# A change to a kernel

A Trainium2 kernel in Tile. Each change is traced through the code before it is run; then its result is given, and at the end why.

## The inputs

From the reference program:

~~~python
D_MODEL = 1024
BATCH = 1
SEQ = 1024
DEPTH = 1
DEC_BATCH = 1
DEC_SEQ = 32
PAST_LEN = 128
CHUNK = 64
SSM_WIDTH = 256
SSM_GROUP = 16
SSM_GROUPS = SSM_WIDTH // SSM_GROUP
SSM_STATE = 64
SGU_WIDTH = 256
SGU_CHUNK = 128
SGU_GROUPS = 4
SGU_GROUP_DIM = SGU_WIDTH // SGU_GROUPS
SB_HEADS = 8
SB_HEAD_DIM = 64
SB_WIDTH = SB_HEADS * SB_HEAD_DIM
SB_BLOCK = 128
N_BRANCH = 3
FFN_HIDDEN = ((8 * D_MODEL + 3 * 256 - 1) // (3 * 256)) * 256
IN_WIDTH = SSM_WIDTH + 2 * SGU_WIDTH + 3 * SB_WIDTH + N_BRANCH * D_MODEL
IN_SPLITS = (SSM_WIDTH,
             SSM_WIDTH + SGU_WIDTH,
             SSM_WIDTH + 2 * SGU_WIDTH,
             SSM_WIDTH + 2 * SGU_WIDTH + SB_WIDTH,
             SSM_WIDTH + 2 * SGU_WIDTH + 2 * SB_WIDTH,
             SSM_WIDTH + 2 * SGU_WIDTH + 3 * SB_WIDTH)
EPS = 1e-6
kernel_name = "hybrid_stream_s5_gmlp_stickbreak_step"
~~~

The reference program's inputs, by name, type and shape:

~~~text
x_prompt: float32 [1, 1024, 1024]
x_sample: float32 [1, 32, 1024]
state_ssm_re: float32 [1, 1, 16, 64]
state_ssm_im: float32 [1, 1, 16, 64]
cache_sb_k: float32 [1, 1, 8, 128, 64]
cache_sb_v: float32 [1, 1, 8, 128, 64]
norm_mix: float32 [1, 1024]
w_in: float32 [1, 1024, 5376]
ssm_a_re: float32 [1, 16, 64]
ssm_a_im: float32 [1, 16, 64]
ssm_b_re: float32 [1, 16, 64, 16]
ssm_b_im: float32 [1, 16, 64, 16]
ssm_c_re: float32 [1, 16, 16, 64]
ssm_c_im: float32 [1, 16, 16, 64]
ssm_d: float32 [1, 256]
ssm_log_dt: float32 [1, 16]
ssm_w_glu: float32 [1, 256, 512]
sgu_norm: float32 [1, 256]
sgu_w: float32 [1, 4, 128, 128]
sgu_b: float32 [1, 4, 128]
w_branch_a: float32 [1, 256, 1024]
w_branch_b: float32 [1, 256, 1024]
w_branch_c: float32 [1, 512, 1024]
w_out: float32 [1, 1024, 1024]
norm_ffn: float32 [1, 1024]
w_gate_up: float32 [1, 1024, 5632]
w_down: float32 [1, 2816, 1024]
norm_final: float32 [1024]
~~~

## The kernel

This version passes the check below. Parts that the changes do not touch are left out, as marked.

~~~python
import math
from contextlib import ExitStack
import concourse.bass as bass
import concourse.tile as tile
from concourse import mybir
from concourse._compat import with_exitstack
from concourse.masks import make_identity
F32 = mybir.dt.float32
F32R = mybir.dt.float32r
BF16 = mybir.dt.bfloat16
I32 = mybir.dt.int32
AF = mybir.ActivationFunctionType
OP = mybir.AluOpType
TP, TS = 1024, 32
T = TP + TS
DM = 1024
KT = DM // 128
NA = 512
NB = T - NA
HALF = (NA, NB)
CHUNKS = ((0, 0, 512, 0), (1, 0, 272, 512), (1, 272, 272, 784))
BLOCKS = tuple((128 * b, 128, b // 4, 128 * (b % 4)) for b in range(8)) + ((1024, 32, 1, 512),)
# ... lines 23 to 25 left out
NP = 134
PI2 = 2.0 * math.pi
def dram_bcast(ap, n, off=0):
    return bass.AP(tensor=ap.tensor, offset=ap.offset + off, ap=[[0, 128], [1, n]])
# ... lines 30 to 37 left out
def trunk_kernel(ctx: ExitStack, tc: tile.TileContext,
# ... lines 39 to 45 left out
    v, g, s, pe, sp = nc.vector, nc.gpsimd, nc.scalar, nc.tensor, nc.sync
    PSUM, DRAM = bass.MemoryType.PSUM, bass.MemoryType.DRAM
    def pool(name, bufs=1, space=None):
        if space is DRAM:
            return tc.tile_pool(name=name, bufs=bufs, space=space)
        if space is not None:
            return tc.tile_pool(name=name, bufs=bufs, space=space, reuse_waits="tile")
        return tc.tile_pool(name=name, bufs=bufs, reuse_waits="tile")
    consts = ctx.enter_context(pool("consts"))
    dram = ctx.enter_context(pool("dram", 1, DRAM))
    rings = []
    hx = ctx.enter_context(pool("hx", 4))
    xp, xs = x_prompt[0], x_sample[0]
    win = w_in[0].rearrange("(k p) c -> p k c", p=128)
    def x_rows(b):
        return xp[128 * b:128 * b + 128] if b < 8 else xs
    q_d = [dram.tile([2, 2, 64, T], F32, name=f"q_d{i}") for i in range(4)]
    k_d = [dram.tile([2, 2, 64, T], F32, name=f"k_d{i}") for i in range(4)]
    v_d = [dram.tile([TP + 1, 128], F32, name=f"v_d{i}") for i in range(4)]
    dv_d = [dram.tile([128, 12, 2, 64], F32, name=f"dv_d{i}") for i in range(NH)]
    vs_d = dram.tile([32, 512], F32, name="vs_d")
    us_d = dram.tile([256, 8, NP], F32, name="us_d")
    ys_d = dram.tile([256, 8, NP], F32, name="ys_d")
    AHEAD = (7, 4)
# ... lines 70 to 76 stand in the diff
    v.tensor_copy(identb, ident)
    maskb = consts.tile([128, 128], BF16, name="maskb")
    v.memset(maskb, 0.0)
    g.affine_select(maskb, maskb, pattern=[[-1, 128]], base=0, channel_multiplier=1,
                    compare_op=OP.is_gt, fill=-1e30)
    def split_weights(src, hi=None, lo=None):
        wh = hi if hi is not None else rings[-1].tile([128, 1024], F32R, name="wh")
        wl = lo if lo is not None else rings[-1].tile([128, 1024], F32R, name="wl")
        raw = rings[-1].tile([128, 1024], F32, name="raw", bufs=2)
# ... lines 86 to 96 left out
    def fm_unit(src, c0):
        return [a.rearrange("p (k c) -> p k c", c=128) for a in split_weights(src[:, :, c0:c0 + 128])]
    def tm_units(src, c0):
        us = [split_weights(src[:, 4 * i:4 * i + 4, c0:c0 + 256]) for i in range(2)]
        return [[a.rearrange("p (k c) -> p k c", c=256) for a in u] for u in us]
    def tm_sample(ps, xt2, us):
        for k in range(KT):
            for e in range(2):
                pe.matmul(ps, xt2[:, k, :], us[k // 4][e][:, k % 4], start=(k == 0 and e == 0), stop=(k == KT - 1 and e == 1))
    def add_pair(dst, ps, tmp):
        s.activation(tmp, ps[32:64], AF.Copy)
        v.tensor_add(dst, ps[0:32], tmp)
    def tm_dense(ps, xt, off, rows, us):
        for k in range(KT):
            mm3(ps, xt[0][:, k, off:off + rows], xt[1][:, k, off:off + rows],
                us[k // 4][0][:, k % 4], us[k // 4][1][:, k % 4], k == 0, k == KT - 1)
    def mm3(ps, ah, al, bh, bl, start, stop):
        pe.matmul(ps, ah, bh, start=start, stop=False)
        pe.matmul(ps, ah, bl, start=False, stop=False)
        pe.matmul(ps, al, bh, start=False, stop=stop)
    def fm_dense(ps, unit, xt, o, n, k0=0, nk=KT):
# ... lines 118 to 124 left out
    def rstd_of(wk, ss, rows, more=EPS):
# ... lines 126 to 133 left out
        for _ in range(3):
# ... lines 135 to 137 left out
    def rms_rstd(wk, src, rows):
        ss = wk.tile([128, 1], F32, name="rs_ss", bufs=2)
# ... lines 140 to 149 stand in the diff
                k = 4 * q + e
                pe.transpose(pt[:, 128 * e:128 * e + rows], dst[:, 128 * k:128 * k + 128], ident[0:rows, 0:rows])
            pv = pt.rearrange("p (a b) -> p a b", b=128)[:, :, 0:rows]
            hi = hl[0][:, 4 * q:4 * q + 4, off:off + rows]
            s.activation(hi, pv, AF.Copy)
            lo = hl[1][:, 4 * q:4 * q + 4, off:off + rows]
            v.tensor_sub(lo, pv, hi.bitcast(F32))
# ... lines 157 to 172 stand in the diff
            return ps1.tile([128, 512], F32, name="p_" + tag, tag=tag)
        early = [True]
        turn_d = [0]
        def ps_dense():
            turn_d[0] += 1
            return ps_tile("av" if early[0] and turn_d[0] % 2 else "d")
        def ps_side():
            return ps_tile("t" if early[0] else "d")
        QS = sam.tile([128, 4, 128], F32, name="QS")
# ... lines 182 to 242 stand in the diff
        unit_next = []
        unit_depth = [1]
        def next_unit(c0):
            assert unit_order[unit_at[0]] == c0
            unit_at[0] += 1
            unit = unit_next.pop(0) if unit_next else fm_unit(win, c0)
# ... lines 249 to 251 left out
        def qk_dense(wk, kk, hp):
# ... lines 253 to 270 left out
            rest = []
            for which in (1, 0):
                unit = next_unit(768 + 512 * which + 128 * hp)
                dst = (q_d, k_d)[which][hp]
                for h, o, n, t0 in CHUNKS:
                    ps = ps_dense()[:, 0:n]
                    for i, c in enumerate(fm_steps(ps, unit, xn[h], o, n)):
                        yield c
                        if i in (3, 7) and rest and not which:
# ... lines 280 to 286 stand in the diff
                        s.activation(full, ps, AF.Copy)
                    v.tensor_sub(qe[:, 1, 0:n], full, qe[:, 0, 0:n].bitcast(F32))
                    for h2 in range(2):
                        sp.dma_start(dst[h2].rearrange("l d t -> d l t")[:, :, t0:t0 + n],
                                     qe[64 * h2:64 * h2 + 64, :, 0:n].bitcast(F32))
                    tc.cur_priority += SOONER
# ... lines 293 to 297 left out
                if which:
                    v.tensor_copy(KS[:, hp, 128:160], k32[:, TP:T])
                    rest = list(range(5))
        def sgu_consts(wk):
            WT = wk.tile([128, 4, 128], F32, name="WT")
            BB = wk.tile([128, 2, 128], F32, name="BB")
            gs = wk.tile([128, 256], F32, name="gs")
            sp.dma_start(gs, dram_bcast(sgu_norm, 256))
            sp.dma_start(WT, sgu_w[0].rearrange("g t s -> t g s"))
            for h2 in range(2):
# ... lines 308 to 314 stand in the diff
            s.activation(WT, pt.rearrange("p (a b) -> p a b", b=128), AF.Copy)
            g.affine_select(WT, WT, pattern=[[0, 4], [1, 128]], base=0, channel_multiplier=-1,
                            compare_op=OP.is_ge, fill=0.0)
            last = wk.tile([128, 1], F32, name="last")
            v.tensor_scalar(last, ident[:, 127:128], -1.0, None, op0=OP.add)
            held = []
            def load_values(i):
                va = vk.tile([128, 12, 64], F32, name="vda")
                vt = vk.tile([128, 12, 2, 64], F32R, name="vdt")
                for r0, tl in enumerate((va, vt[:, :, 0, :].bitcast(F32))):
                    src = v_d[i // 2][r0:r0 + TP, 64 * (i % 2):64 * (i % 2) + 64].rearrange("(b s) c -> s b c", s=128)
# ... lines 326 to 328 left out
            def differences():
                i, va, vt = held.pop()
                hi = vt[:, :, 0, :]
                vb = hi.bitcast(F32)
                v.tensor_sub(va[:, 0:8], va[:, 0:8], vb[:, 0:8])
                v.scalar_tensor_tensor(va[:, 8:12], vb[:, 8:12], last, va[:, 8:12], op0=OP.mult, op1=OP.add)
                s.activation(hi, va, AF.Copy)
# ... lines 336 to 341 stand in the diff
                vb = wk.tile([128, 256], F32, name="vb", bufs=2)
                if b == 8:
                    ps = ps_dense()[0:64, 0:256]
                    tm_sample(ps, xn2, us)
                    add_pair(vb[0:32], ps, wk.tile([32, 256], F32, name="jk", bufs=1))
                    s.activation(vb[0:32], vb[0:32], AF.Copy, accum_out=sm)
# ... lines 348 to 356 left out
                v.scalar_tensor_tensor(VN[0:rows, b], vb[0:rows], r, gs[0:rows], op0=OP.mult, op1=OP.mult)
                if b == 8:
                    sp.dma_start(sgu_v_s[0, 0], VN[0:32, 8])
                fill(1.5)
                if held:
# ... lines 362 to 378 stand in the diff
                    for c in range(4 if q < 2 else 1):
                        for h2 in range(2):
                            gi = 2 * ft + h2
                            if q < 2:
                                pe.matmul(pm[64 * h2:64 * h2 + 64, 128 * c:128 * c + 128],
                                          VN[:, 4 * q + c, 64 * gi:64 * gi + 64], WT[:, gi, :], start=True, stop=True)
                            else:
                                pe.matmul(pm[64 * h2:64 * h2 + 64, 0:32], VN[0:32, 8, 64 * gi:64 * gi + 64],
                                          WT[0:32, gi, 0:32], start=True, stop=True)
                    yt = wk.tile([128, 512], F32, name="yt", bufs=2)
                    if q < 2:
                        v.tensor_add(yt.rearrange("p (a b) -> p a b", b=128), pm.rearrange("p (a b) -> p a b", b=128),
                                     BB[:, ft, None, :].to_broadcast([128, 4, 128]))
# ... lines 392 to 435 stand in the diff
            v.tensor_copy(s0, sm[:, 2:4, :])
            are, aim, ld = [sm[:, n, :] for n in (0, 1, 4)]
            cnt = [5]
            def new():
                cnt[0] += 1
# ... lines 441 to 443 left out
            def exp(dst, src):
# ... lines 445 to 452 left out
                v.tensor_scalar(dst, rr, 1.0 / math.factorial(8), 1.0 / math.factorial(7), op0=OP.mult, op1=OP.add)
                for n in range(6, -1, -1):
# ... lines 455 to 461 stand in the diff
            v.tensor_mul(ang, aim, dt)
            v.tensor_scalar(k, ang, 1.0 / PI2, None, op0=OP.mult)
# ... lines 464 to 466 left out
            src = ang
            for c in (c1, c2, PI2 - c1 - c2):
                v.scalar_tensor_tensor(r, k, -c, src, op0=OP.mult, op1=OP.add)
                src = r
# ... lines 471 to 547 left out
            v.tensor_mul(fr, fr, den)
            v.tensor_mul(fi, ni, are)
# ... lines 550 to 555 stand in the diff
            fb = [a[:, :, None].to_broadcast([128, 8, 16]) for a in (fr, fi)]
            cmul(v, tb[:, 0], tb[:, 1], Br, Bi, braw[:, 0], braw[:, 1], fb[0], fb[1])
            big = pl.tile([128, 2, 8, 8, 16], F32, name="big")
            tg = pl.tile([128, 2, 4, 9, 16], F32, name="tg")
            halves = (slice(0, 4), slice(4, 8))
            for h in halves:
                pb = [a[:, h, 7::-1][:, :, :, None].to_broadcast([128, 4, 8, 16]) for a in (Pr, Pi)]
# ... lines 563 to 570 stand in the diff
                    pt = ps_tile("z")
# ... lines 572 to 583 stand in the diff
                pc = [a[:, h, :, None].to_broadcast([128, 4, 9, 16]) for a in (Pr, Pi)]
                cc = [CT[:, n, h, None, :].to_broadcast([128, 4, 9, 16]) for n in range(2)]
                cmul(v, tg[:, 0], tg[:, 1], CAr[:, h], CAi[:, h], cc[0], cc[1], pc[0], pc[1])
            v.tensor_scalar(CAi, CAi, -1.0, None, op0=OP.mult)
            Bd = pl.tile([128, 2, 8, 32], F32, name="Bd", tag="te")
            g.memset(Bd, 0.0)
            for n, a in enumerate((Br, Bi)):
                for g2 in range(2):
# ... lines 592 to 599 stand in the diff
                pt = ps_tile("z")
                for e in range(4):
                    gp = 4 * q + e
                    o = pt[0:32, 128 * e:128 * e + 128]
                    pe.matmul(o, Bd[:, 0, gp, :], flat(CAr[:, gp, 0:8, :]), start=True, stop=False)
# ... lines 605 to 610 stand in the diff
            eye = pl.tile([32, 16], F32, name="eye")
            v.tensor_add(eye, ident[0:32, 0:16], ident[0:32, 16:32])
            td = pl.tile([32, 8, 16], F32, name="td")
            v.tensor_mul(td, eye[:, None, :].to_broadcast([32, 8, 16]), dc[:, :, None].to_broadcast([32, 8, 16]))
# ... lines 615 to 617 left out
            for j in range(8):
# ... lines 619 to 628 stand in the diff
                for h, o, n, t0 in CHUNKS:
                    ps = ps_dense()[:, 0:n]
                    fm_dense(ps, unit, xn[h], o, n)
                    w = ua.rearrange("p j n -> p n j")
                    n0, pr = t0 // 8, min(n, TP - t0)
                    s.activation(w[:, n0:n0 + pr // 8, :], ps[:, 0:pr].rearrange("p (n j) -> p n j", j=8), AF.Copy)
# ... lines 635 to 641 stand in the diff
                sp.dma_start(U[16 * j:16 * j + 16], us_d.rearrange("(g c) j n -> j c g n", c=16)[j])
            fill(10)
            V = pl.tile([128, 2, 8, NP], F32, name="V", tag="s5b", bufs=4)
            for gp in range(8):
                pv = ps_tile("z")
# ... lines 647 to 688 left out
            for q in range(6):
                py = ps_tile("z")
                h2, h = q % 2, 64 * (q % 2)
                gs = list(range(3 * (q // 2), min(8, 3 * (q // 2) + 3)))
# ... lines 693 to 705 left out
            s.activation(G, G, AF.Sigmoid, scale=2.0 * math.sqrt(2.0 / math.pi))
# ... lines 707 to 713 stand in the diff
            yl = pl.tile([128, 2, 8 * NP], F32R, name="yl", tag="s5b", bufs=4)
            s.activation(yh, yg, AF.Copy)
            v.tensor_sub(yl, yg, yh.bitcast(F32))
            wh, wl = [gw[:, e].rearrange("p (k c) -> p k c", c=512) for e in range(2)]
            n = 2 * NP
            za = pl.tile([128, 2, T], F32, name="za", tag="s5b", bufs=4)
            for c in range(4):
                for m in range(2):
                    pz = []
# ... lines 723 to 729 stand in the diff
                        pz.append(ps)
                    sg = pl.tile([128, 2 * NP], F32, name="sgl", bufs=1)
                    s.activation(sg, pz[1], AF.Sigmoid)
                    p3 = pz[0].rearrange("p (j n) -> p j n", n=NP)
                    s3 = sg.rearrange("p (j n) -> p j n", n=NP)
                    for lo, cnt, base in ((0, 128, 0), (129, 4, TP)):
# ... lines 736 to 743 stand in the diff
                kt = at.tile([128, TP], F32R, name="kst", bufs=3)
                sp.dma_start(kt.bitcast(F32), k_d[hp][h2].rearrange("l d t -> (l d) t")[:, 0:TP])
                return kt
            def load_values(hp, h2):
                vt = at.tile([128, 12, 2, 64], F32R, name="vt", bufs=3)
# ... lines 749 to 755 stand in the diff
            qs = {}
            def load_q(hp, tp, h2):
                q2 = at.tile([128, 2, 256], F32R, name="q2", bufs=3)
                for e in range(2):
                    sp.dma_start(q2[64 * e:64 * e + 64].bitcast(F32),
                                 q_d[hp][h2].rearrange("l d t -> d l t")[:, :, 256 * tp:256 * tp + 256])
                qs[hp, tp, h2] = q2
            def scores(u, tt):
                hp, tp, h2 = u
                kst = heads[hp, h2][0]
                q2 = qs[u]
# ... lines 767 to 770 left out
                om = at.tile([128, 1024], F32, name="om", bufs=4)
                for c0, w in cs:
# ... lines 773 to 780 left out
                    s.activation(om[:, c0:c0 + e], z[:, 0:e], AF.Sigmoid, scale=-0.125)
                rev = om[:, 0:n][:, ::-1]
# ... lines 783 to 788 stand in the diff
                diag = p == tp
                for e in range(4):
                    if diag and e == 0:
                        continue
                    sb, tt = 2 * p + 1 - e // 2, e % 2
# ... lines 794 to 804 stand in the diff
            def apply(u, p, wh, wl):
                hp, tp, h2 = u
                if (hp, tp) not in avs:
                    avs[hp, tp] = ps_tile("av")
                av2 = avs[hp, tp]
                av = av2[:, 256 * h2:256 * h2 + 256]
                vt = heads[hp, h2][1]
                for i in range(2):
                    b = 8 + p if p == tp and i == 0 else 2 * p + 1 - i
                    lhs = vt[:, b].rearrange("p l d -> p (l d)")
# ... lines 815 to 826 stand in the diff
                if i < len(units):
                    hp, tp, h2 = units[i]
                    new = (hp, h2) not in heads
                    if new:
                        heads[hp, h2] = [load_head(hp, h2)]
# ... lines 832 to 867 stand in the diff
            s.activation(KS[:, :, 0:128], pt.rearrange("p (a b) -> p a b", b=128), AF.Copy)
# ... lines 869 to 873 left out
            po = ps_tile("av")
            fill(3)
            for gr in range(2):
                z = ps_tile("z")
                for e in range(4):
# ... lines 879 to 885 stand in the diff
                v.memset(om[:, 160:161], 1.0)
                for e in range(4):
                    for a, fv in ((sg, 0.0), (om, 1.0)):
                        d = a[32 * e:32 * e + 32, 128:160]
                        g.affine_select(d, d, pattern=[[-1, 32]], base=0, channel_multiplier=1,
                                        compare_op=OP.is_gt, fill=fv)
                rev = om[:, 0:160][:, ::-1]
                v.tensor_tensor_scan(rev, rev, rev, 1.0, op0=OP.mult, op1=OP.bypass)
                v.tensor_mul(sg, sg, om[:, 1:161])
                fill(5)
# ... lines 896 to 902 stand in the diff
                for e in range(4):
                    h = 2 * e + gr
# ... lines 905 to 914 stand in the diff
                for h, o, n, t0 in CHUNKS:
                    if h != half:
# ... lines 917 to 923 stand in the diff
        credit = [0.0]
# ... lines 925 to 931 stand in the diff
                    tasks.pop(0)
# ... lines 933 to 967 stand in the diff
    rings.append(ctx.enter_context(pool("ring", 4)))
    late = ctx.enter_context(pool("late", 1))
    hy = ctx.enter_context(pool("hy", 4))
    ps2 = ctx.enter_context(pool("ps2", 6, PSUM))
    hS = late.tile([32, 1024], F32, name="hS")
    mt2 = late.tile([128, 8, 64], F32R, name="mt2")
    gb = late.tile([128, 1024], F32, name="gb", tag="g", bufs=1)
    def ps_any():
        return ps2.tile([128, 512], F32, name="p2", tag="p2")
    H = [None, None]
    def h_rows(b):
        return H[b // 4][:, b % 4, :] if b < 8 else hS
    def load_h(half, after):
        H[half] = hx.tile([128, 4, 1024], F32, name=f"h{half}", tag="hx")
        v.tensor_copy(H[half][:, 0, 0:1], after[:, 0:1])
        sp.dma_start(H[half], xp[NA * half:NA * half + NA].rearrange("(b t) c -> t b c", t=128))
        if half:
            sp.dma_start(hS, xs)
# ... lines 986 to 991 stand in the diff
        def gate(m):
            sig = []
            for br in range(3):
                sg = wk.tile([128, NB], F32, name="sgg", bufs=6)
                sig.append(sg)
# ... lines 997 to 999 left out
                unit = fm_unit(win, 2304 + 1024 * br + 128 * m)
                for o, n in parts:
                    pg = ps_any()[:, 0:n]
                    fm_dense(pg, unit, xn[half], o, n)
                    s.activation(sg[:, o:o + n], pg, AF.Sigmoid)
            return sig
# ... lines 1006 to 1017 stand in the diff
            bu = [a.rearrange("p (k c) -> p k c", c=128) for a in split_weights([wa[:, :, c], wb[:, :, c], wc[:, :, c]])]
            acc = wk.tile([128, NB], F32, name="acc", bufs=2)
            for br, (k0, nk) in enumerate(((0, 2), (2, 2), (4, 4))):
# ... lines 1021 to 1038 left out
    def out_proj(half, mt):
        wo = w_out[0].rearrange("(k p) c -> p k c", p=128)
        for q in range(4):
            us = tm_units(wo, 256 * q)
# ... lines 1043 to 1057 left out
        for b, (t0, rows, h, off) in enumerate(BLOCKS):
# ... lines 1059 to 1074 left out
        sp.dma_start(gfin, bass.AP(tensor=norm_final.tensor, offset=norm_final.offset, ap=[[0, 128], [1, 1024]]))
# ... lines 1076 to 1169 left out
def kernel(**inputs):
# ... lines 1171 to 1176 left out
    for name in _INS:
        a = _np.ascontiguousarray(inputs[name])
        arrays[f"in_{name}_dram"] = a
        args.append(nc.dram_tensor(f"in_{name}_dram", a.shape, mybir.dt.from_np(a.dtype), kind="ExternalInput").ap())
    for i, shape in enumerate(_OUTS):
        args.append(nc.dram_tensor(f"out_{i}_dram", shape, F32, kind="ExternalOutput").ap())
# ... lines 1183 to 1186 left out
~~~

## The check

Each version is built for the chip and then run in the instruction-level simulator with its race detector on. The run must end, and the outputs must be finite and agree with the reference within bounds. A version can fail by a data race, a semaphore race, a deadlock, NaN or inf, wrong values, a read of memory that it has not written, or a refusal by the build. The simulator fills memory that was never written with NaN and refuses most reads of bytes that still belong to an earlier tile. Tile gives a tile its slot at its first write; tiles of one tag take their slots in the order in which the code first writes them, while other ready work may be reordered; a deadlock over slots is found when the kernel is built. The race detector takes semaphore waits and drains, with what follows from them, as order. Queue order serves between TensorE's matmuls and transposes, except in the row-tile case below; on another engine it does not order a compute instruction's write after an earlier compute instruction's read, whatever the distance. It also counts as data races, when nothing orders them, two engines on one PSUM bank and 32-partition quadrant, reads included; two matmuls from different row tiles of one tiling mode into one bank and quadrant; and two Pool instructions in which different Q7 cores both read or both write the same 16 partitions, the cores being counted from each operand's start partition. A wait on an engine's compute instruction covers its earlier compute instructions. Most reads of SBUF or PSUM bytes last written under another tensor's name are refused, padding included.

## Change 1, to the kernel above

~~~diff
--- before.py
+++ after.py
@@ -70,7 +70,7 @@
     SOONER = 1000
     sig_d = [[[dram.tile([128, HALF[h]], F32, name=f"sig_d{h}_{m}_{br}") for br in range(3)] for m in range(AHEAD[h])]
              for h in range(2)]
-    y_d = [[dram.tile([128, HALF[h]], F32, name=f"y_d{k}_{h}") for h in range(2)] for k in range(8)]
+    y_d = [[dram.tile([2, 128, HALF[h]], F32, name=f"y_d{k}_{h}") for h in range(2)] for k in range(8)]
     ident = consts.tile([128, 128], F32, name="ident")
     make_identity(nc, ident)
     identb = consts.tile([128, 128], BF16, name="identb")
@@ -140,10 +140,9 @@
         junk = wk.tile([128, 1024], F32, name="junk", bufs=1)
         s.activation(junk[0:rows], src, AF.Square, scale=1.0 / 32, accum_out=ss[0:rows])
         return rstd_of(wk, ss[0:rows], rows)
-    def norm_scale(wk, src, dst, gb, rows):
+    def norm_T(wk, psp, tag, src, dst, gb, rows, hl, off, pair=None):
         r = rms_rstd(wk, src, rows)
         v.scalar_tensor_tensor(dst, src, r, gb[0:rows], op0=OP.mult, op1=OP.mult)
-    def norm_turn(psp, tag, dst, rows, hl, off, pair=None):
         for q in range(2):
             pt = psp.tile([128, 512], F32, name="ptn", tag=tag, bufs=2)
             for e in range(4):
@@ -157,16 +156,12 @@
             if pair is not None:
                 g.tensor_copy(pair[:, 4 * q:4 * q + 4, 0:32], hi.bitcast(F32))
                 g.tensor_copy(pair[:, 4 * q:4 * q + 4, 32:64], lo.bitcast(F32))
-    def norm_T(wk, psp, tag, src, dst, gb, rows, hl, off, pair=None):
-        norm_scale(wk, src, dst, gb, rows)
-        norm_turn(psp, tag, dst, rows, hl, off, pair)
     def half_tile(p, name, tag, dt=F32R):
         return p.tile([128, 8, NB], dt, name=name, tag=tag)
     xn = [(half_tile(hx, f"xnh{h}", "hx"), half_tile(hx, f"xnl{h}", "hx")) for h in range(2)]
     with ExitStack() as ph1:
-        ph1.enter_context(tc.manual_schedule(engines={mybir.EngineType.PE, mybir.EngineType.DVE}))
         ps1 = ph1.enter_context(pool("ps1", 2, PSUM))
-        rings.append(ph1.enter_context(pool("ring1", 5)))
+        rings.append(ph1.enter_context(pool("ring1", 4)))
         qk = ph1.enter_context(pool("qk", 1))
         sam = ph1.enter_context(pool("sam", 1))
         def ps_tile(tag):
@@ -182,61 +177,46 @@
         KS = sam.tile([128, 4, 160], F32, name="KS")
         xn2 = sam.tile([128, 8, 64], F32R, name="xn2")
         g.memset(QS, 0.0)
-        def first_norm(p0):
-            order = (0, 1, 2, 3, 4, 5, 8, 6, 7)
-            xts, xgs = {}, {}
-            def load(b):
-                rows = BLOCKS[b][1]
-                xts[b] = p0.tile([128, 1024], F32, name="xt", bufs=3)
-                sp.dma_start(xts[b][0:rows], x_rows(b))
-            def scale(b):
-                rows = BLOCKS[b][1]
-                xgs[b] = p0.tile([128, 1024], F32, name="xg", bufs=2)
-                norm_scale(p0, xts.pop(b)[0:rows], xgs[b][0:rows], gmix, rows)
-            def values(b):
+        v_units = []
+        with pool("p0", 1) as p0:
+            gmix = p0.tile([128, 1024], F32, name="gmix")
+            for b in (0, 1, 2, 3, 4, 5, 8, 6, 7):
                 t0, rows, h, off = BLOCKS[b]
-                for hc in range(2):
-                    if b == 8:
-                        ps = ps_dense()[0:64, 0:256]
-                        tm_sample(ps, xn2, us[hc])
-                        vs = p0.tile([32, 256], F32, name="v32", bufs=2)
-                        add_pair(vs, ps, vs)
-                        sp.dma_start(sb_v_s[0, 0, 4 * hc:4 * hc + 4].rearrange("h t d -> t h d"),
-                                     vs.rearrange("t (h d) -> t h d", d=64))
-                        sp.dma_start(vs_d[:, 256 * hc:256 * hc + 256], vs)
-                        continue
-                    ps = ps_dense()[0:rows, 0:256]
-                    tm_dense(ps, xn[h], off, rows, us[hc])
-                    tc.cur_priority -= SOONER
-                    v32 = p0.tile([128, 256], F32, name="v32", bufs=2)
-                    s.activation(v32, ps, AF.Copy)
-                    s.dma_start(sb_v_p[0, 0, 4 * hc:4 * hc + 4, t0:t0 + 128].rearrange("h t d -> t h d"),
-                                v32.rearrange("t (h d) -> t h d", d=64))
-                    for i in range(2):
-                        s.dma_start(v_d[2 * hc + i][1 + t0:129 + t0, :], v32[:, 128 * i:128 * i + 128])
-                    tc.cur_priority += SOONER
-            load(0)
-            gmix = p0.tile([128, 1024], F32, name="gmix")
-            sp.dma_start(gmix, dram_bcast(norm_mix, 1024))
-            us = [tm_units(win, 1792)]
-            load(1)
-            us.append(tm_units(win, 2048))
-            load(2)
-            z = p0.tile([1, 128], F32, name="vz")
-            g.memset(z, 0.0)
+                xt = p0.tile([128, 1024], F32, name="xt", bufs=3)
+                sp.dma_start(xt[0:rows], x_rows(b))
+                if b == 0:
+                    sp.dma_start(gmix, dram_bcast(norm_mix, 1024))
+                if b < 2:
+                    v_units.append(tm_units(win, 1792 + 256 * b))
+                xg = p0.tile([128, 1024], F32, name="xg", bufs=2)
+                norm_T(p0, ps1, "t", xt[0:rows], xg[0:rows], gmix, rows, xn[h], off, xn2 if b == 8 else None)
+        def v_dense(wk):
+            us = v_units
+            z = wk.tile([1, 128], F32, name="vz")
+            v.memset(z, 0.0)
             for i in range(4):
                 sp.dma_start(v_d[i][0:1, :], z)
-            scale(0)
-            for i, b in enumerate(order):
+            for b, hc in [(b, hc) for b in range(6) for hc in range(2)] + [(b, hc) for hc in range(2) for b in (8, 6, 7)]:
                 t0, rows, h, off = BLOCKS[b]
-                if i + 1 < len(order):
-                    scale(order[i + 1])
-                if i + 3 < len(order):
-                    load(order[i + 3])
-                norm_turn(ps1, "t", xgs.pop(b)[0:rows], rows, xn[h], off, xn2 if b == 8 else None)
-                if i:
-                    values(order[i - 1])
-            return lambda: values(order[-1])
+                if b == 8:
+                    ps = ps_dense()[0:64, 0:256]
+                    tm_sample(ps, xn2, us[hc])
+                    vs = wk.tile([32, 256], F32, name="v32", bufs=2)
+                    add_pair(vs, ps, vs)
+                    sp.dma_start(sb_v_s[0, 0, 4 * hc:4 * hc + 4].rearrange("h t d -> t h d"),
+                                 vs.rearrange("t (h d) -> t h d", d=64))
+                    sp.dma_start(vs_d[:, 256 * hc:256 * hc + 256], vs)
+                    continue
+                ps = ps_dense()[0:rows, 0:256]
+                tm_dense(ps, xn[h], off, rows, us[hc])
+                tc.cur_priority -= SOONER
+                v32 = wk.tile([128, 256], F32, name="v32", bufs=2)
+                s.activation(v32, ps, AF.Copy)
+                s.dma_start(sb_v_p[0, 0, 4 * hc:4 * hc + 4, t0:t0 + 128].rearrange("h t d -> t h d"),
+                             v32.rearrange("t (h d) -> t h d", d=64))
+                for i in range(2):
+                    s.dma_start(v_d[2 * hc + i][1 + t0:129 + t0, :], v32[:, 128 * i:128 * i + 128])
+                tc.cur_priority += SOONER
         unit_order = [(768 + 512 * which + 128 * hp) for hp in range(4) for which in (1, 0)]
         unit_order += [2304 + 1024 * br + 128 * m for h in range(2) for m in range(AHEAD[h]) for br in range(3)]
         unit_at = [0]
@@ -280,7 +260,7 @@
                             k_out(rest.pop(0))
                             yield 0.22
                     tc.cur_priority -= SOONER
-                    qe = wk.tile([128, 2, 512], F32R, name="qe", bufs=2)
+                    qe = wk.tile([128, 2, 512], F32R, name="qe", bufs=3)
                     s.activation(qe[:, 0, 0:n], ps, AF.Copy)
                     full = k32[:, t0:t0 + n] if which else ps
                     if which:
@@ -308,7 +288,7 @@
                 sp.dma_start(BB[64 * h2:64 * h2 + 64],
                              bass.AP(tensor=sgu_b.tensor, offset=sgu_b.offset + 128 * h2, ap=[[0, 64], [256, 2], [1, 128]]))
             return WT, BB, gs
-        def sgu(wk, vk, us, WT, BB, gs):
+        def sgu(wk, vk, WT, BB, gs):
             pt = ps_tile("t")
             for i in range(4):
                 pe.transpose(pt[:, 128 * i:128 * i + 128], WT[:, i], ident)
@@ -336,6 +316,7 @@
                 v.tensor_sub(vt[:, :, 1, :], va, hi.bitcast(F32))
                 sp.dma_start(dv_d[i], vt.bitcast(F32))
             VN = wk.tile([128, 9, 256], F32, name="VN")
+            us = tm_units(win, 512)
             for b, (t0, rows, h, off) in enumerate(BLOCKS):
                 st = wk.tile([128, 2], F32, name="st", bufs=2)
                 sm, ss = st[0:rows, 0:1], st[0:rows, 1:2]
@@ -362,17 +343,13 @@
                     differences()
                 if b < 8:
                     load_values(b)
-                if b == 7:
-                    unit = fm_unit(win, 256)
             for ft in range(2):
                 UB = wk.tile([128, T], F32, name="UB", bufs=1)
+                unit = fm_unit(win, 256 + 128 * ft)
                 for h, o, n, t0 in CHUNKS:
                     ps = ps_dense()[:, 0:n]
                     fm_dense(ps, unit, xn[h], o, n)
                     s.activation(UB[:, t0:t0 + n], ps, AF.Copy)
-                    if o + n == HALF[0] and not h:
-                        unit_b = fm_unit(win, 0 if ft else 384)
-                unit = unit_b
                 for q in range(3):
                     w = 512 if q < 2 else 32
                     pm = ps_tile("z")
@@ -392,44 +369,23 @@
                     else:
                         v.tensor_add(yt[:, 0:32], pm[:, 0:32], BB[:, ft, 0:32])
                     v.tensor_mul(yt[:, 0:w], yt[:, 0:w], UB[:, 512 * q:512 * q + w])
+                    yo = wk.tile([128, 2, 512], F32R, name="yo", bufs=2)
+                    s.activation(yo[:, 0, 0:w], yt[:, 0:w], AF.Copy)
+                    v.tensor_sub(yo[:, 1, 0:w], yt[:, 0:w], yo[:, 0, 0:w].bitcast(F32))
+                    d = y_d[2 + ft][min(q, 1)].rearrange("l p t -> p l t")
                     o = 512 if q == 2 else 0
-                    sp.dma_start(y_d[2 + ft][min(q, 1)][:, o:o + w], yt[:, 0:w])
-            return unit
-        pending = []
-        def pump(n):
-            for _ in range(min(n, len(pending))):
-                op, a, k = pending.pop(0)
-                getattr(nc.vector, op)(*a, **k)
-        class Later:
-            now = True
-            def __getattr__(self, op):
-                def put(*a, **k):
-                    pending.append((op, a, k))
-                    if self.now:
-                        pump(len(pending))
-                return put
+                    sp.dma_start(d[:, :, o:o + w], yo[:, :, 0:w].bitcast(F32))
         def s5_setup(pl, keep, out):
-            v = Later()
             rows = pl.tile([128, 128], F32, name="rows")
             rv = lambda a: a.rearrange("(gp g2) p -> gp (g2 p)", g2=2)
             for n, a in enumerate((ssm_a_re[0], ssm_a_im[0], state_ssm_re[0, 0], state_ssm_im[0, 0])):
                 sp.dma_start(rows[8 * n:8 * n + 8, :], rv(a))
             lt = pl.tile([40, 2], F32, name="lt")
             sp.dma_start(lt[32:40, :], ssm_log_dt[0].rearrange("(gp g2) -> gp g2", g2=2))
-            nc.vector.tensor_copy(rows[32:40, :].rearrange("a (g2 p) -> a g2 p", p=64), lt[32:40, :, None].to_broadcast([8, 2, 64]))
-            braw = pl.tile([128, 2, 8, 16], F32, name="braw")
-            for n, b in enumerate((ssm_b_re, ssm_b_im)):
-                sp.dma_start(braw[:, n], bass.AP(tensor=b.tensor, offset=b.offset, ap=[[16, 128], [2048, 8], [1, 16]]))
-            craw = pl.tile([128, 2, 128], F32, name="craw")
-            for n, c in enumerate((ssm_c_re, ssm_c_im)):
-                for g2 in range(2):
-                    sp.dma_start(craw[:, n, 64 * g2:64 * g2 + 64],
-                                 bass.AP(tensor=c.tensor, offset=c.offset + g2 * 1024, ap=[[2048, 8], [64, 16], [1, 64]]))
-            dr = pl.tile([8, 32], F32, name="dr")
-            sp.dma_start(dr, ssm_d[0].rearrange("(gp c) -> gp c", c=32))
-            yield
+            v.tensor_copy(rows[32:40, :].rearrange("a (g2 p) -> a g2 p", p=64), lt[32:40, :, None].to_broadcast([8, 2, 64]))
             pt = ps_tile("z")
             pe.transpose(pt[:, 0:40], rows[0:40, :], ident[0:40, 0:40])
+            yield
             sm = pl.tile([128, 46, 8], F32, name="sm")
             s0 = keep.tile([128, 2, 8], F32, name="s0")
             v.tensor_copy(sm[:, 0:5, :], pt[:, 0:40].rearrange("p (a b) -> p a b", b=8))
@@ -455,7 +411,6 @@
                     v.tensor_mul(dst, dst, rr)
                     v.tensor_scalar(dst, dst, 1.0 / math.factorial(n), None, op0=OP.add)
                 v.tensor_mul(dst, dst, ki)
-            v.now = False
             exp(dt, ld)
             v.tensor_mul(t, are, dt)
             exp(mag, t)
@@ -550,6 +505,9 @@
             v.tensor_mul(t1, nr, aim)
             v.tensor_sub(fi, fi, t1)
             v.tensor_mul(fi, fi, den)
+            braw = pl.tile([128, 2, 8, 16], F32, name="braw")
+            for n, b in enumerate((ssm_b_re, ssm_b_im)):
+                sp.dma_start(braw[:, n], bass.AP(tensor=b.tensor, offset=b.offset, ap=[[16, 128], [2048, 8], [1, 16]]))
             Br = pl.tile([128, 8, 16], F32, name="Br")
             Bi = pl.tile([128, 8, 16], F32, name="Bi")
             tb = pl.tile([128, 2, 8, 16], F32, name="tb")
@@ -563,8 +521,6 @@
                 bb = [a[:, h, None, :].to_broadcast([128, 4, 8, 16]) for a in (Br, Bi)]
                 cmul(v, tg[:, 0, :, 0:8], tg[:, 1, :, 0:8], big[:, 0, h], big[:, 1, h], bb[0], bb[1], pb[0], pb[1])
             yield
-            v.now = True
-            pump(len(pending))
             BT = keep.tile([128, 2, 8, 128], F32, name="BT")
             for n in range(2):
                 for q in range(2):
@@ -572,12 +528,16 @@
                     for e in range(4):
                         pe.transpose(pt[:, 128 * e:128 * e + 128], big[:, n, 4 * q + e].rearrange("p j c -> p (j c)"), ident)
                     s.activation(BT[:, n, 4 * q:4 * q + 4], pt.rearrange("p (a b) -> p a b", b=128), AF.Copy)
+            craw = pl.tile([128, 2, 128], F32, name="craw")
+            for n, c in enumerate((ssm_c_re, ssm_c_im)):
+                for g2 in range(2):
+                    sp.dma_start(craw[:, n, 64 * g2:64 * g2 + 64],
+                                 bass.AP(tensor=c.tensor, offset=c.offset + g2 * 1024, ap=[[2048, 8], [64, 16], [1, 64]]))
             pt = ps_tile("z")
             for n in range(2):
                 pe.transpose(pt[:, 128 * n:128 * n + 128], craw[:, n], ident)
             CT = pl.tile([128, 2, 8, 16], F32, name="CT")
             v.tensor_copy(CT, pt[:, 0:256].rearrange("p (n a b) -> p n a b", n=2, b=16))
-            v.now = False
             CAr = keep.tile([128, 8, 9, 16], F32, name="CAr")
             CAi = keep.tile([128, 8, 9, 16], F32, name="CAi")
             for h in halves:
@@ -592,8 +552,6 @@
                     r = slice(64 * g2, 64 * g2 + 64)
                     v.tensor_copy(Bd[r, n, :, 16 * g2:16 * g2 + 16], a[r])
             yield
-            v.now = True
-            pump(len(pending))
             KK = pl.tile([32, 8, 128], F32, name="KK", tag="tg")
             flat = lambda a: a.rearrange("p j c -> p (j c)")
             for q in range(2):
@@ -605,6 +563,8 @@
                     pe.matmul(o, Bd[:, 1, gp, :], flat(CAi[:, gp, 0:8, :]), start=False, stop=True)
                 s.activation(KK[:, 4 * q:4 * q + 4], pt[0:32].rearrange("p (a b) -> p a b", b=128), AF.Copy)
             dc = pl.tile([32, 8], F32, name="dc")
+            dr = pl.tile([8, 32], F32, name="dr")
+            sp.dma_start(dr, ssm_d[0].rearrange("(gp c) -> gp c", c=32))
             pt = ps_tile("z")
             pe.transpose(pt[0:32, 0:8], dr, ident[0:8, 0:8])
             v.tensor_copy(dc, pt[0:32, 0:8])
@@ -619,10 +579,9 @@
                 for g2 in range(2):
                     sp.dma_start(D[16 * j:16 * j + 16, 8 * g2:8 * g2 + 8, 16 * j:128], KK[16 * g2:16 * g2 + 16, :, 0:128 - 16 * j])
             out.update(Er=Er, Ei=Ei, R8=R8, BT=BT, CAr=CAr, CAi=CAi, D=D, s0r=s0[:, 0, :], s0i=s0[:, 1, :])
-        def ua_dense(wk, unit):
+        def ua_dense(wk):
             for ft in range(2):
-                if not ft:
-                    unit_b = fm_unit(win, 128)
+                unit = fm_unit(win, 128 * ft)
                 ua = wk.tile([128, 8, NP], F32, name="ua", tag="s5b", bufs=4)
                 v.memset(ua[:, :, 128:129], 0.0)
                 v.memset(ua[:, :, 133:134], 0.0)
@@ -635,7 +594,6 @@
                     if pr < n:
                         s.activation(w[:, 129:133, :], ps[:, pr:n].rearrange("p (n j) -> p n j", j=8), AF.Copy)
                 sp.dma_start(us_d[128 * ft:128 * ft + 128], ua)
-                unit = unit_b
         def s5_main(pl, S):
             U = pl.tile([128, 16, NP], F32, name="U", tag="s5b", bufs=4)
             for j in range(8):
@@ -707,7 +665,7 @@
             v.tensor_mul(G, G, Y)
             for j in range(8):
                 sp.dma_start(ys_d.rearrange("(g c) j n -> j c g n", c=16)[j], G[16 * j:16 * j + 16])
-            fill(28)
+            fill(24)
             yg = U.rearrange("p a n -> p (a n)").rearrange("p (k t) -> p k t", k=2)
             sp.dma_start(yg, ys_d.rearrange("(k p) j n -> p k (j n)", p=128))
             yh = pl.tile([128, 2, 8 * NP], F32R, name="yh", tag="s5b", bufs=4)
@@ -723,7 +681,7 @@
                     for e in range(2):
                         ps = ps_tile("t")[:, 0:n]
                         mt = 128 * (m + 2 * e)
-                        fill(0.6)
+                        fill(1.3)
                         for k in range(2):
                             mm3(ps, wh[:, k, mt:mt + 128], wl[:, k, mt:mt + 128],
                                 yh[:, k, n * c:n * c + n], yl[:, k, n * c:n * c + n], k == 0, k == 1)
@@ -736,8 +694,11 @@
                         dst = za[:, m, base:base + 8 * cnt].rearrange("p (n j) -> p j n", j=8)[:, 2 * c:2 * c + 2, :]
                         v.tensor_mul(dst, p3[:, :, lo:lo + cnt], s3[:, :, lo:lo + cnt])
             for m in range(2):
+                yo = pl.tile([128, 2, T], F32R, name="yoa", tag="s5b", bufs=4)
+                s.activation(yo[:, 0], za[:, m], AF.Copy)
+                v.tensor_sub(yo[:, 1], za[:, m], yo[:, 0].bitcast(F32))
                 for h in range(2):
-                    sp.dma_start(y_d[m][h], za[:, m, NA * h:NA * h + HALF[h]])
+                    sp.dma_start(y_d[m][h].rearrange("l p t -> p l t"), yo[:, :, NA * h:NA * h + HALF[h]].bitcast(F32))
         def attention(at):
             cnt = [0]
             def load_head(hp, h2):
@@ -749,7 +710,7 @@
                 sp.dma_start(vt.bitcast(F32), dv_d[2 * hp + h2])
                 return vt
             heads = {}
-            diags = [[at.tile([128, 512], F32R, name=f"wd{i}{e}") for e in range(2)] for i in range(2)]
+            diags = [[at.tile([128, 512], F32R, name=f"wd{i}{e}") for e in range(2)] for i in range(3)]
             for d in diags:
                 for e, a in enumerate(d):
                     g.tensor_scalar(a[:, 0:128], ident, 0.0, 1.0 - e, op0=OP.mult, op1=OP.add)
@@ -783,6 +744,14 @@
                 v.tensor_tensor_scan(rev, rev, rev, 1.0, op0=OP.mult, op1=OP.bypass)
                 return om
             avs = {}
+            late = []
+            def store():
+                (hp, tp, h2), yo, ty = late.pop()
+                v.tensor_sub(yo[:, 1], ty, yo[:, 0].bitcast(F32))
+                o = 256 * (tp % 2)
+                for e in range(2):
+                    sp.dma_start(y_d[4 + hp][tp // 2].rearrange("l p t -> p l t")[64 * e:64 * e + 64, :, o:o + 256],
+                                 yo[:, :, 256 * e:256 * e + 256].bitcast(F32))
             def turn(u, ws, p):
                 tp = u[1]
                 pt = ps_tile("t")
@@ -794,11 +763,11 @@
                     pe.transpose(pt[:, 128 * e:128 * e + 128], ws[tt][:, 128 * sb:128 * sb + 128], ident)
                 lo = 128 if diag else 0
                 if diag:
-                    wh, wl = diags[cnt[0] % 2]
+                    wh, wl = diags[cnt[0] % 3]
                     cnt[0] += 1
                 else:
-                    wh = at.tile([128, 512], F32R, name="wth", bufs=2)
-                    wl = at.tile([128, 512], F32R, name="wtl", bufs=2)
+                    wh = at.tile([128, 512], F32R, name="wth", bufs=3)
+                    wl = at.tile([128, 512], F32R, name="wtl", bufs=3)
                 s.activation(wh[:, lo:512], pt[:, lo:512], AF.Copy)
                 v.tensor_sub(wl[:, lo:512], pt[:, lo:512], wh[:, lo:512].bitcast(F32))
                 return u, p, wh, wl
@@ -815,12 +784,12 @@
                     pe.matmul(av, lhs, wh[:, 256 * i:256 * i + 256], start=(p == 0 and i == 0), stop=False)
                     pe.matmul(av, lhs, wl[:, 256 * i:256 * i + 256], start=False, stop=(p == tp and i == 1))
                 if h2 and p == tp:
-                    ty = at.tile([64, 512], F32, name="yo", bufs=2)
+                    yo = at.tile([64, 2, 512], F32R, name="yo")
+                    ty = yo[:, 1].bitcast(F32)
                     s.activation(ty, av2[64:128], AF.Copy)
                     v.tensor_add(ty, av2[0:64], ty)
-                    o = 256 * (tp % 2)
-                    for e in range(2):
-                        sp.dma_start(y_d[4 + hp][tp // 2][64 * e:64 * e + 64, o:o + 256], ty[:, 256 * e:256 * e + 256])
+                    s.activation(yo[:, 0], ty, AF.Copy)
+                    late.append((u, yo, ty))
             units = [(hp, 3 - tp if hp == 3 else tp, h2) for hp in range(4) for tp in range(4) for h2 in range(2)]
             beside = 2.0
             def ahead(i):
@@ -832,36 +801,41 @@
                     load_q(hp, tp, h2)
                     if new:
                         heads[hp, h2].append(load_values(hp, h2))
-            ck = at.tile([128, 8, 64], F32, name="ck")
             for i in range(2):
                 ahead(i)
-            sp.dma_start(ck, cache_sb_k[0, 0].rearrange("h s d -> s h d"))
             fill(12)
             ws = [scores(units[0], 0), scores(units[0], 1)]
             fill(2)
-            held = None
+            held = []
             for i, u in enumerate(units):
                 ahead(i + 2)
                 nxt = units[i + 1] if i + 1 < len(units) else None
                 wn = []
                 part = beside / (u[1] + 2)
                 for p in range(u[1] + 1):
-                    now = turn(u, ws, p)
+                    held.append(turn(u, ws, p))
                     if nxt and len(wn) < 2:
                         wn.append(scores(nxt, len(wn)))
-                    if held:
-                        apply(*held)
-                    held = now
+                    if late:
+                        store()
+                    if len(held) > 2:
+                        apply(*held.pop(0))
                     fill(part)
                 if nxt and len(wn) < 2:
                     wn.append(scores(nxt, len(wn)))
                 fill(part)
                 qs.pop(u)
                 ws = wn
-            fill(2)
-            apply(*held)
-            sample_attention(at, ck)
-        def sample_attention(wk, ck):
+            for h in held:
+                fill(2)
+                apply(*h)
+            fill(1)
+            store()
+            sample_attention(at)
+        def sample_attention(wk):
+            ck = wk.tile([128, 1024], F32, name="ck", tag="om", bufs=4)[:, 0:512].rearrange("p (h d) -> p h d", d=64)
+            sp.dma_start(ck, cache_sb_k[0, 0].rearrange("h s d -> s h d"))
+            fill(5)
             pt = ps_tile("t")
             for hp in range(4):
                 pe.transpose(pt[:, 128 * hp:128 * hp + 128], ck[:, 2 * hp:2 * hp + 2].rearrange("p a b -> p (a b)"), ident)
@@ -879,7 +853,7 @@
                     hp, r = e, slice(64 * gr, 64 * gr + 64)
                     pe.matmul(z[:, 0:160], QS[r, hp, :], KS[r, hp, :], start=(e == 0), stop=(e == 3))
                 fill(4)
-                sg = wk.tile([128, 160], F32, name="sgs", bufs=1)
+                sg = wk.tile([128, 512], F32, name="sgs", tag="q2", bufs=3)[:, 0:160]
                 om = wk.tile([128, 1024], F32, name="oms", tag="om", bufs=4)[:, 0:161]
                 s.activation(sg, z[:, 0:160], AF.Sigmoid, scale=0.125)
                 s.activation(om[:, 0:160], z[:, 0:160], AF.Sigmoid, scale=-0.125)
@@ -896,7 +870,7 @@
                 pt = ps_tile("t")
                 pe.transpose(pt[:, 0:128], sg[:, 0:128], ident)
                 pe.transpose(pt[0:32, 128:256], sg[:, 128:160], ident)
-                wt = wk.tile([128, 512], F32, name="wts", tag="wtl", bufs=2)
+                wt = wk.tile([128, 512], F32, name="wts", tag="wtl", bufs=3)
                 v.tensor_copy(wt[:, 0:128], pt[:, 0:128])
                 v.tensor_copy(wt[0:32, 128:256], pt[0:32, 128:256])
                 fill(2)
@@ -905,10 +879,12 @@
                     o = po[64 * gr:64 * gr + 64, 32 * e:32 * e + 32]
                     pe.matmul(o, CV[:, h, :], wt[:, 32 * e:32 * e + 32], start=True, stop=False)
                     pe.matmul(o, VS[:, 64 * h:64 * h + 64], wt[0:32, 128 + 32 * e:160 + 32 * e], start=False, stop=True)
-            yo = wk.tile([128, 512], F32, name="yos", tag="yo", bufs=2)[:, 0:128]
-            v.tensor_copy(yo, po[:, 0:128])
+            yo = wk.tile([128, 2, 512], F32R, name="yos", tag="yo")[:, :, 0:128]
+            v.tensor_copy(yo[:, 0], po[:, 0:128])
+            v.tensor_sub(yo[:, 1], po[:, 0:128], yo[:, 0].bitcast(F32))
             for hp in range(4):
-                sp.dma_start(y_d[4 + hp][1][:, 512:544], yo[:, 32 * hp:32 * hp + 32])
+                sp.dma_start(y_d[4 + hp][1].rearrange("l p t -> p l t")[:, :, 512:544],
+                             yo[:, :, 32 * hp:32 * hp + 32].bitcast(F32))
         def gate_ahead(wk, half, m):
             for br in range(3):
                 unit = next_unit(2304 + 1024 * br + 128 * m)
@@ -917,7 +893,7 @@
                         continue
                     ps = ps_dense()[:, 0:n]
                     yield from fm_steps(ps, unit, xn[h], o, n)
-                    sg = wk.tile([128, 512], F32, name="sga", tag="qe", bufs=2)[:, 0:n]
+                    sg = wk.tile([128, 512], F32, name="sga", tag="qe", bufs=3)[:, 0:n]
                     s.activation(sg, ps, AF.Sigmoid)
                     s.dma_start(sig_d[half][m][br][:, o:o + n], sg)
         tasks = []
@@ -925,7 +901,6 @@
         def fill(us):
             credit[0] += us
             while tasks and credit[0] > 0:
-                pump(3)
                 try:
                     credit[0] -= next(tasks[0])
                 except StopIteration:
@@ -933,35 +908,31 @@
         def finish(task):
             while task in tasks:
                 fill(1.0)
-        with pool("p0", 1) as p0:
-            rest = first_norm(p0)
-            rest()
         with pool("s5k", 1) as s5k:
             sgc = sgu_consts(s5k)
-            with pool("s5t", 1) as s5t, pool("kk", 1) as kk:
+            with pool("s5t", 1) as s5t, pool("pv", 1) as pv, pool("kk", 1) as kk:
                 qk_tasks = [qk_dense(qk, kk, hp) for hp in range(4)]
                 tasks.extend(qk_tasks)
                 tasks.extend(gate_ahead(qk, h, m) for h in range(2) for m in range(AHEAD[h]))
                 S = {}
                 setup = s5_setup(s5t, s5k, S)
                 next(setup)
-                fill(7)
+                v_dense(pv)
+                next(setup)
+                finish(qk_tasks[0])
                 next(setup)
                 finish(qk_tasks[1])
-                next(setup)
-                finish(qk_tasks[2])
                 for _ in setup:
                     pass
-                us = tm_units(win, 512)
                 finish(qk_tasks[3])
             with pool("sgu", 1) as sg, pool("vd", 1) as vk:
-                unit = sgu(sg, vk, us, *sgc)
+                sgu(sg, vk, *sgc)
             with pool("s5m", 1) as s5m:
-                ua_dense(s5m, unit)
+                ua_dense(s5m)
                 unit_depth[0] = 3
                 s5_main(s5m, S)
         early[0] = False
-        with pool("at", 1) as at:
+        with pool("at", 1) as at, tc.manual_schedule(engines={mybir.EngineType.PE, mybir.EngineType.DVE}):
             attention(at)
         while tasks:
             fill(1.0)
@@ -986,6 +957,9 @@
     def gates(half, wk):
         yt = [half_tile(hy, f"y{e}_{half}", "hy") for e in range(2)]
         mt = [half_tile(hy, f"m{e}_{half}", "hy") for e in range(2)]
+        for k in range(8):
+            for e in range(2):
+                sp.dma_start(yt[e][:, k, 0:HALF[half]].bitcast(F32), y_d[k][half][e])
         wa, wb, wc = [w[0].rearrange("(k p) c -> p k c", p=128) for w in (w_branch_a, w_branch_b, w_branch_c)]
         n0 = HALF[half]
         parts = [(o, n) for h, o, n, t0 in CHUNKS if h == half]
@@ -1006,12 +980,6 @@
         order = list(range(8))
         order = order[AHEAD[half]:] + order[:AHEAD[half]]
         sig = gate(order[0])
-        for k in range(8):
-            raw = rings[-1].tile([128, 1024], F32, name="raw", bufs=2)[:, 0:n0]
-            sp.dma_start(raw, y_d[k][half])
-            hi, lo = [t[:, k, 0:n0] for t in yt]
-            s.activation(hi, raw, AF.Copy)
-            g.tensor_sub(lo, raw, hi.bitcast(F32))
         for i, m in enumerate(order):
             nxt = gate(order[i + 1]) if i < 7 else None
             c = slice(128 * m, 128 * m + 128)
~~~

### Trace

1. Diff hunks in order.
   - `y_d` gains a leading plane of 2.
   - `norm_scale`/`norm_turn` merge into `norm_T`.
   - `manual_schedule` moves from phase 1 to the attention; `ring1` drops from 5 to 4.
   - `first_norm` becomes a loop plus `v_dense`.
   - `qe`/`sga` go to 3 buffers.
   - `sgu` and `ua_dense` fetch their own weight units; `sgu` writes a two-plane `yo`.
   - `Later`/`pump` are removed; the `s5_setup` loads move later.
   - `fill(28)` becomes 24 and 0.6 becomes 1.3. `s5_main` writes `yoa` in tag `s5b`.
   - The attention gets 3 `diags`, 3 `wth`/`wtl`, a `late` list with `store()`, and a `held` list.
   - `ck` moves to tag `om`, `sgs` to tag `q2`; `yos` gets two planes.
   - `gates` loads `yt` straight from `y_d`.

2. Layout of `y_d`. The tile is `[2, 128, HALF[h]]`, and `y_d[k][half][e]` is `[128, HALF[half]]`, matching `yt[e][:, k, 0:HALF[half]]`. The producers use `rearrange("l p t -> p l t")`, giving `[128, 2, t]`, which matches `yo[:, :, ...]`. Partitions stay in dim 0 on the SBUF side. Plane 0 is the rounded copy and plane 1 the remainder, in every producer. Shapes agree.

3. Do four ring slots suffice before `v_dense`? Two `tm_units` calls make four `wh` and four `wl`, filling the slots. No `fill` stands between them and the end of `v_dense`, so no fifth unit is needed while these are held. In `sgu`, `us` takes two and the task stream about two more (the current unit and one ahead); those turn over as their matmuls finish. At `unit_depth[0] = 3` there are three ahead and one current, which is four. The body of the prefetch is left out, but nothing printed exceeds four.

4. `v_dense` order. For b 0..5 both hc are done, then 8, 6, 7 for hc 0 and the same for hc 1. All 18 pairs are covered. `vz` is zeroed by VectorE and stored to row 0 of each `v_d`. `xn2` is filled by GpSimd from SBUF at b = 8, before its read. No gap here.

5. `s5_setup` yields. The first `next` reaches the yield after the `rows` transpose; the later ones follow the setup in code order. `braw`, `craw` and `dr` are each loaded before their readers. With `Later` gone, vector calls are issued where written, so no pending operation is lost. `pump(3)` leaves `fill` together with its definition.

6. `yoa` in `s5b`. It holds 2 × 1056 floats = 8448 bytes, against 8576 for `U`. When it is first written, `yh`, `yl` and the `yg` view have had their last reads, and only `za` is live of the four. Both trips get slots. `yoa` covers 0:512 and 512:1056, both halves of `y_d[0..1]`.

7. `sgu` output. q = 0 writes half 0, columns 0:512. q = 1 writes half 1, 0:512, and q = 2 writes half 1, 512:544. `y_d[2]` and `y_d[3]` are complete.

8. Attention space. The printed tiles of `at` are om 16384, kst 12288, vt 18432, q2 6144, diags 12288, wth and wtl 12288, and yo 4096, 81920 bytes in all. With hx 69632, ring 40960, qe 12288, QS/KS/xn2 6656 and the three printed masks 1024, the sum is 212480 against about 212,800. `CV`, `VS` and other constants are in lines left out, so the total cannot be closed. Moving `ck` and `sgs` into existing tags adds nothing there.

9. Buffers for the deeper `held`. `held.append(turn(...))` then `if len(held) > 2: apply(*held.pop(0))`. At a turn two entries are waiting and a third is being made. `wth`, `wtl` and `diags` have three each, so the fourth turn reuses the set whose apply was just issued. That holds.

10. Is every `late` entry stored? `apply` appends when `h2 and p == tp`; `store()` does one `late.pop()`. The loop order is turn, scores, `if late: store()`, apply. First trips: turn (0,0,0), turn (0,0,1), then turn (0,1,0) p=0 applies (0,0,0). Turn (0,1,0) p=1 applies (0,0,1), appending. The next turn, (0,1,1) p=0, stores it. A middle trip behaves alike: an entry appended at one turn is stored at the next.

11. Last trips. For hp = 3, tp runs 3, 2, 1, 0, so the final turns are (3,1,0) p0, p1; (3,1,1) p0, p1; (3,0,0) p0; (3,0,1) p0. Each turn applies the one two before it.
   - Turn (3,0,0): applies (3,1,1) p0; nothing is appended, as p ≠ tp.
   - Turn (3,0,1): `if late` finds the list empty, then `apply` runs for (3,1,1) p1. Here h2 = 1 and p == tp = 1, so one entry is appended. The loop ends.

12. The tail: `for h in held: fill(2); apply(*h)` applies (3,0,0), which appends nothing, and (3,0,1), which appends a second entry. Then there is a single `store()`. It pops the newest, (3,0,1), and writes `y_d[7][0]` columns 0:256. Entry (3,1,1) stays in the list for good. `fill` never calls `store`, and `sample_attention` writes only `y_d[4 + hp][1]`, columns 512:544.

13. What is missing? For (3,1,1), `tp // 2` = 0 and `o = 256`, so columns 256:512 of `y_d[7][0]`, both planes and all 128 partitions, are never written. No other printed line writes them. `y_d` is its own tile per k and half, with no earlier owner.

14. Who reads them? `gates` runs `sp.dma_start(yt[e][:, k, 0:HALF[half]].bitcast(F32), y_d[k][half][e])`. For k = 7, half = 0 it takes columns 0:512, including the unwritten 256. They would feed the branch C matmuls as NaN if the read itself were let through.

15. Does the single `yo` slot deadlock first? The second `yo` waits only for the first tile's recorded accesses, the ACT copies and the VectorE add. The missing `store` recorded none, so the slot frees. There is no cycle, and the bytes are simply abandoned.

16. `sample_attention`. `ck` in tag `om` is loaded before its transposes. `sg` in tag `q2` is written over all 160 columns before its reads. `yos` reads one PSUM operand per instruction. Nothing here is earlier or more certain.

17. Weighing. The lost store is fixed by Python control flow and occurs on every schedule. Space stays uncertain because of unseen lines. The forecast is a read by `gates` of `y_d[7][0]` columns that were never written. The same fault could instead be reported as the NaN those bytes carry, which is the nearest alternative.

Verdict before the run: it reads memory that it has not written, or goes out of bounds (chance of passing: 4 in 100).

### Result

The version produced NaN or inf.

~~~text
NonfiniteError: y_d7_0_133 has 32768 nan elements, 50%
~~~

## Trying a fix

Steps 12 to 14 found this fault. The 32768 NaN elements are the 128 × 256 unstored columns of `y_d7_0`, half of one 128 × 512 plane read by `gates`. The older entry needs its own `store()` before the last `apply` takes the single `yo` slot.

~~~diff
--- before.py
+++ after.py
@@ -828,4 +828,6 @@
                 ws = wn
             for h in held:
+                if late:
+                    store()
                 fill(2)
                 apply(*h)
~~~

The first trip of the tail now stores (3,1,1), columns 256:512 of both planes; its `apply` appends nothing, the second appends (3,0,1), and the final `store()` takes that one. The order keeps one `yo` live at a time, so no cycle arises over its slot. No tile is added and space is unchanged. What remains is a second fault in the later phase, which this stop may have hidden; nothing printed points to one. Chance of passing: 88 in 100.

The patched version passed the check.

The patched version passed, so the lost store was the only fault that this check reports; it was not run on a chip. The patch cures the fault and keeps the deferred stores and the deeper `held` list. It adds only the VectorE subtraction and the two output DMAs of the older entry, ahead of the two remaining applies. An `if late: store()` directly after the unit loop would mend it as well; no run tested that.

## Why change 1 failed

The deciding rule comes from the code: every entry that `apply` appends to `late` needs its own `store()`, and with one `yo` slot that call must stand before the next entry's tile is first written. In the kernel before the change, `apply` issued the `y_d` DMAs itself, so no output could be left behind. A chip would be harmed too (not run): no instruction fills those bytes, so branch C would multiply leftover DRAM contents.

The trace in hindsight. The cause was right, but the verdict put the failure as a read of unwritten memory, where the check reported NaN; step 17 named that as the nearest alternative. Steps 11 to 13 decided it, and the patched version's pass bears them out. Step 8's sum of 212480 recounts, but it left `CV`, `VS` and others open; since the version ran, the build found space and no slot cycle, which settles what steps 3 and 8 left open and agrees with step 15. Step 3's prefetch depth rested on left-out lines. No second fault was named, and the pass shows none.

To carry over. When a kernel's output store is deferred through a list, count appends against pops over the last loop trips and the tail by hand, and check which entry each pop takes and which columns stay unwritten.
